# Earlier transpose and copy of the packed parameter columns at the start of the tensor and vector streams

A Trainium2 kernel in raw Bass, reviewed for correctness before it was run.

## The reference

~~~python
import jax, jax.numpy as jnp
from jax import lax
import numpy as np
D_MODEL = 1024
BATCH = 1
SEQ = 512
DEPTH = 2
CONV_WIDTH = D_MODEL // 2
LRU_WIDTH = D_MODEL // 2
LRU_HEADS = 8
LRU_HEAD_DIM = LRU_WIDTH // LRU_HEADS
LRU_C = 8.0
SHORT_CONV_W = 3
REC_CONV_W = 4
IN_AB = 3 * CONV_WIDTH + 2 * LRU_WIDTH
MIX_AB = CONV_WIDTH + LRU_WIDTH
N_HEADS = 16
HEAD_DIM = D_MODEL // N_HEADS
ATTN_WIDTH = N_HEADS * HEAD_DIM
ROT_DIM = HEAD_DIM // 4
ROPE_THETA = 500000.0
DILATED_PATTERNS = ((128, 1), (512, 4), (2048, 16))
QUERY_BLOCK = 64
N_EXPERTS = 16
N_GROUPS = 4
EXPERTS_PER_GROUP = N_EXPERTS // N_GROUPS
TOP_K = 2
EXPERT_FF = D_MODEL // 2
DISPATCH_BLOCK = 128
N_EVEN = (DEPTH + 1) // 2
N_ODD = DEPTH // 2
EPS = 1e-6
NEG_INF = -1e30
kernel_name = "hybrid_conv_lru_dilated_attn_grouped_moe_encoder"
def rmsnorm(x, g):
    xf = x.astype(jnp.float32)
    y = xf * lax.rsqrt(jnp.mean(xf * xf, axis=-1, keepdims=True) + EPS)
    return (y * g.astype(jnp.float32)).astype(x.dtype)
def modulate(h, shift, scale):
    return h * (1 + scale[:, None, :]) + shift[:, None, :]
def depthwise_conv(u, w, left):
    K = w.shape[0]
    S = u.shape[1]
    up = jnp.pad(u, ((0, 0), (left, K - 1 - left), (0, 0)))
    out = up[:, 0:S] * w[0]
    for k in range(1, K):
        out = out + up[:, k:k + S] * w[k]
    return out
def _linear_recurrence_combine(e1, e2):
    a1, b1 = e1
    a2, b2 = e2
    return a1 * a2, a2 * b1 + b2
def rglru(xr, wa, ba, wx, bx, lam, reverse):
    Bz, S, C = xr.shape
    xh = xr.reshape(Bz, S, LRU_HEADS, LRU_HEAD_DIM)
    r = jax.nn.sigmoid(jnp.einsum('bshi,hij->bshj', xh, wa).reshape(Bz, S, C) + ba).astype(jnp.float32)
    i = jax.nn.sigmoid(jnp.einsum('bshi,hij->bshj', xh, wx).reshape(Bz, S, C) + bx).astype(jnp.float32)
    log_a = -LRU_C * r * jax.nn.softplus(-lam.astype(jnp.float32))
    a = jnp.exp(log_a)
    mult = jnp.sqrt(-jnp.expm1(2.0 * log_a))
    b = xr.astype(jnp.float32) * i * mult
    _, h = lax.associative_scan(_linear_recurrence_combine, (a, b), axis=1, reverse=reverse)
    return h
def conv_lru_mixer(h, w_in, conv_a_w, conv_b_w, conv_b_b, lru_wa, lru_ba, lru_wx, lru_bx, lru_lambda, w_out):
    z = h @ w_in
    cw, lw = CONV_WIDTH, LRU_WIDTH
    a_val = z[..., 0:cw]
    a_gb = z[..., cw:2 * cw]
    a_gc = z[..., 2 * cw:3 * cw]
    b_gate = z[..., 3 * cw:3 * cw + lw]
    b_in = z[..., 3 * cw + lw:3 * cw + 2 * lw]
    y_a = a_gb * depthwise_conv(a_gc * a_val, conv_a_w, 1)
    xr = depthwise_conv(b_in, conv_b_w, 1) + conv_b_b
    h_rec = (rglru(xr, lru_wa[0], lru_ba[0], lru_wx[0], lru_bx[0], lru_lambda[0], False)
             + rglru(xr, lru_wa[1], lru_ba[1], lru_wx[1], lru_bx[1], lru_lambda[1], True))
    y_b = jax.nn.gelu(b_gate) * h_rec.astype(h.dtype)
    return jnp.concatenate([y_a, y_b], axis=-1) @ w_out
def partial_rotary(t, positions):
    inv_freq = ROPE_THETA ** (-jnp.arange(0, ROT_DIM, 2, dtype=jnp.float32) / ROT_DIM)
    ang = positions.astype(jnp.float32)[..., None] * inv_freq
    cos = jnp.cos(ang)[:, :, None, :]
    sin = jnp.sin(ang)[:, :, None, :]
    tr = t[..., :ROT_DIM].astype(jnp.float32)
    t1, t2 = tr[..., :ROT_DIM // 2], tr[..., ROT_DIM // 2:]
    rot = jnp.concatenate([t1 * cos - t2 * sin, t2 * cos + t1 * sin], axis=-1)
    return jnp.concatenate([rot.astype(t.dtype), t[..., ROT_DIM:]], axis=-1)
def band_attention(q, k, v, radius):
    Bz, G, L, H, hd = q.shape
    qb = QUERY_BLOCK
    nb = -(-L // qb)
    Lp = nb * qb
    span = qb + 2 * radius
    qp = jnp.pad(q, ((0, 0), (0, 0), (0, Lp - L), (0, 0), (0, 0)))
    kp = jnp.pad(k, ((0, 0), (0, 0), (radius, radius + Lp - L), (0, 0), (0, 0)))
    vp = jnp.pad(v, ((0, 0), (0, 0), (radius, radius + Lp - L), (0, 0), (0, 0)))
    kidx = jnp.arange(nb)[:, None] * qb + jnp.arange(span)[None, :]
    kb = kp[:, :, kidx]
    vb = vp[:, :, kidx]
    qblk = qp.reshape(Bz, G, nb, qb, H, hd)
    qpos = jnp.arange(nb)[:, None] * qb + jnp.arange(qb)[None, :]
    kpos = kidx - radius
    valid = ((jnp.abs(qpos[:, :, None] - kpos[:, None, :]) <= radius)
             & (kpos[:, None, :] >= 0) & (kpos[:, None, :] < L))
    s = jnp.einsum('bgnqhd,bgnkhd->bgnhqk', qblk, kb).astype(jnp.float32) * (hd ** -0.5)
    s = jnp.where(valid[:, None], s, NEG_INF)
    m = jnp.max(s, axis=-1, keepdims=True)
    p = jnp.exp(s - m)
    den = jnp.sum(p, axis=-1, keepdims=True)
    o = jnp.einsum('bgnhqk,bgnkhd->bgnqhd', p, vb.astype(jnp.float32)) / jnp.swapaxes(den, 3, 4)
    lse = jnp.swapaxes((m + jnp.log(den))[..., 0], 3, 4)
    o = o.reshape(Bz, G, Lp, H, hd)[:, :, :L]
    lse = lse.reshape(Bz, G, Lp, H)[:, :, :L]
    return o, lse
def dilated_attention(q, k, v):
    Bz, S, H, hd = q.shape
    outs, lses = [], []
    for (w, d) in DILATED_PATTERNS:
        radius = w // (2 * d)
        def to_sub(t):
            return t.reshape(Bz, S // d, d, H, hd).transpose(0, 2, 1, 3, 4)
        o, lse = band_attention(to_sub(q), to_sub(k), to_sub(v), radius)
        outs.append(o.transpose(0, 2, 1, 3, 4).reshape(Bz, S, H, hd))
        lses.append(lse.transpose(0, 2, 1, 3).reshape(Bz, S, H))
    wts = jax.nn.softmax(jnp.stack(lses, axis=-1), axis=-1)
    return jnp.einsum('bshp,pbshd->bshd', wts, jnp.stack(outs, axis=0))
def dilated_attn_mixer(h, positions, w_qkv, w_o):
    Bz, S, _ = h.shape
    qkv = (h @ w_qkv).reshape(Bz, S, 3, N_HEADS, HEAD_DIM)
    q = partial_rotary(qkv[:, :, 0], positions)
    k = partial_rotary(qkv[:, :, 1], positions)
    v = qkv[:, :, 2]
    o = dilated_attention(q, k, v).astype(h.dtype)
    return o.reshape(Bz, S, ATTN_WIDTH) @ w_o
def grouped_moe(h, router_w, router_bias, w_gate, w_up, w_down):
    Bz, S, D = h.shape
    T = Bz * S
    hf = h.reshape(T, D)
    scores = jax.nn.sigmoid((hf @ router_w).astype(jnp.float32))
    biased = scores + router_bias.astype(jnp.float32)
    grouped = biased.reshape(T, N_GROUPS, EXPERTS_PER_GROUP)
    group_score = jnp.sum(lax.top_k(grouped, 2)[0], axis=-1)
    best_group = jnp.argmax(group_score, axis=-1)
    in_group = (jnp.arange(N_EXPERTS) // EXPERTS_PER_GROUP)[None, :] == best_group[:, None]
    _, top_idx = lax.top_k(jnp.where(in_group, biased, -jnp.inf), TOP_K)
    top_s = jnp.take_along_axis(scores, top_idx, axis=-1)
    top_w = top_s / jnp.sum(top_s, axis=-1, keepdims=True)
    n_assign = T * TOP_K
    e_flat = top_idx.reshape(-1)
    w_flat = top_w.reshape(-1)
    tok_flat = jnp.arange(n_assign, dtype=jnp.int32) // TOP_K
    order = jnp.argsort(e_flat)
    e_sorted = e_flat[order]
    counts = jnp.zeros((N_EXPERTS,), jnp.int32).at[e_flat].add(1)
    padded = ((counts + DISPATCH_BLOCK - 1) // DISPATCH_BLOCK) * DISPATCH_BLOCK
    start = jnp.cumsum(counts) - counts
    pend = jnp.cumsum(padded)
    pstart = pend - padded
    dest = pstart[e_sorted] + (jnp.arange(n_assign, dtype=jnp.int32) - start[e_sorted])
    cap = n_assign + N_EXPERTS * DISPATCH_BLOCK
    n_blocks = cap // DISPATCH_BLOCK
    slot_tok = jnp.full((cap,), T, jnp.int32).at[dest].set(tok_flat[order])
    slot_w = jnp.zeros((cap,), jnp.float32).at[dest].set(w_flat[order])
    block_start = jnp.arange(n_blocks, dtype=jnp.int32) * DISPATCH_BLOCK
    block_expert = jnp.minimum(jnp.searchsorted(pend, block_start, side='right'), N_EXPERTS - 1)
    hpad = jnp.concatenate([hf, jnp.zeros((1, D), hf.dtype)], axis=0)
    xs = hpad[slot_tok].reshape(n_blocks, DISPATCH_BLOCK, D)
    def expert_block(args):
        xb, e = args
        return (jax.nn.silu(xb @ w_gate[e]) * (xb @ w_up[e])) @ w_down[e]
    yb = lax.map(expert_block, (xs, block_expert)).reshape(cap, D)
    out = jnp.zeros((T + 1, D), jnp.float32).at[slot_tok].add(yb.astype(jnp.float32) * slot_w[:, None])
    return out[:T].reshape(Bz, S, D).astype(h.dtype)
def setup_inputs(seed: int = 0) -> dict:
    key = jax.random.key(seed)
    ks = iter(jax.random.split(key, 32))
    nrm = lambda shape, scale: jax.random.normal(next(ks), shape, jnp.float32) * scale
    x = nrm((BATCH, SEQ, D_MODEL), 1.0)
    c = nrm((BATCH, D_MODEL), 1.0)
    offset = jax.random.randint(next(ks), (BATCH, 1), 0, 1024, dtype=jnp.int32)
    positions = (jnp.arange(SEQ, dtype=jnp.int32)[None, :] + offset).astype(jnp.int32)
    mod_w = nrm((DEPTH, D_MODEL, 6 * D_MODEL), 0.5 * D_MODEL ** -0.5)
    mod_b = nrm((DEPTH, 6 * D_MODEL), 0.02)
    norm_mix_g = 1.0 + nrm((DEPTH, D_MODEL), 0.02)
    norm_ffn_g = 1.0 + nrm((DEPTH, D_MODEL), 0.02)
    final_norm_g = 1.0 + nrm((D_MODEL,), 0.02)
    w_in_ab = nrm((N_EVEN, D_MODEL, IN_AB), D_MODEL ** -0.5)
    conv_a_w = nrm((N_EVEN, SHORT_CONV_W, CONV_WIDTH), SHORT_CONV_W ** -0.5)
    conv_b_w = nrm((N_EVEN, REC_CONV_W, LRU_WIDTH), REC_CONV_W ** -0.5)
    conv_b_b = nrm((N_EVEN, LRU_WIDTH), 0.02)
    lru_wa = nrm((N_EVEN, 2, LRU_HEADS, LRU_HEAD_DIM, LRU_HEAD_DIM), LRU_HEAD_DIM ** -0.5)
    lru_ba = nrm((N_EVEN, 2, LRU_WIDTH), 0.02)
    lru_wx = nrm((N_EVEN, 2, LRU_HEADS, LRU_HEAD_DIM, LRU_HEAD_DIM), LRU_HEAD_DIM ** -0.5)
    lru_bx = nrm((N_EVEN, 2, LRU_WIDTH), 0.02)
    u = jax.random.uniform(next(ks), (N_EVEN, 2, LRU_WIDTH), jnp.float32, 0.9, 0.999)
    s_lam = u ** (1.0 / LRU_C)
    lru_lambda = jnp.log(s_lam) - jnp.log1p(-s_lam)
    w_out_ab = nrm((N_EVEN, MIX_AB, D_MODEL), MIX_AB ** -0.5)
    w_qkv = nrm((N_ODD, D_MODEL, 3 * ATTN_WIDTH), D_MODEL ** -0.5)
    w_o = nrm((N_ODD, ATTN_WIDTH, D_MODEL), ATTN_WIDTH ** -0.5)
    router_w = nrm((D_MODEL, N_EXPERTS), D_MODEL ** -0.5)
    router_bias = nrm((N_EXPERTS,), 0.01)
    expert_w_gate = nrm((DEPTH, N_EXPERTS, D_MODEL, EXPERT_FF), D_MODEL ** -0.5)
    expert_w_up = nrm((DEPTH, N_EXPERTS, D_MODEL, EXPERT_FF), D_MODEL ** -0.5)
    expert_w_down = nrm((DEPTH, N_EXPERTS, EXPERT_FF, D_MODEL), EXPERT_FF ** -0.5)
    return {"x": x, "c": c, "positions": positions, "mod_w": mod_w, "mod_b": mod_b,
            "norm_mix_g": norm_mix_g, "norm_ffn_g": norm_ffn_g, "final_norm_g": final_norm_g,
            "w_in_ab": w_in_ab, "conv_a_w": conv_a_w, "conv_b_w": conv_b_w, "conv_b_b": conv_b_b,
            "lru_wa": lru_wa, "lru_ba": lru_ba, "lru_wx": lru_wx, "lru_bx": lru_bx,
            "lru_lambda": lru_lambda, "w_out_ab": w_out_ab, "w_qkv": w_qkv, "w_o": w_o,
            "router_w": router_w, "router_bias": router_bias, "expert_w_gate": expert_w_gate,
            "expert_w_up": expert_w_up, "expert_w_down": expert_w_down}
def reference(x, c, positions, mod_w, mod_b, norm_mix_g, norm_ffn_g, final_norm_g,
              w_in_ab, conv_a_w, conv_b_w, conv_b_b, lru_wa, lru_ba, lru_wx, lru_bx,
              lru_lambda, w_out_ab, w_qkv, w_o, router_w, router_bias,
              expert_w_gate, expert_w_up, expert_w_down):
    cs = jax.nn.silu(c)
    for l in range(DEPTH):
        mod = cs @ mod_w[l] + mod_b[l]
        sh1, sc1, g1, sh2, sc2, g2 = jnp.split(mod, 6, axis=-1)
        h = modulate(rmsnorm(x, norm_mix_g[l]), sh1, sc1)
        if l % 2 == 0:
            j = l // 2
            y = conv_lru_mixer(h, w_in_ab[j], conv_a_w[j], conv_b_w[j], conv_b_b[j], lru_wa[j], lru_ba[j],
                               lru_wx[j], lru_bx[j], lru_lambda[j], w_out_ab[j])
        else:
            j = l // 2
            y = dilated_attn_mixer(h, positions, w_qkv[j], w_o[j])
        x = x + g1[:, None, :] * y
        h = modulate(rmsnorm(x, norm_ffn_g[l]), sh2, sc2)
        x = x + g2[:, None, :] * grouped_moe(h, router_w, router_bias,
                                             expert_w_gate[l], expert_w_up[l], expert_w_down[l])
    return rmsnorm(x, final_norm_g)
_drawn_inputs = setup_inputs
def setup_inputs(seed=0):
    import zlib
    import numpy as np
    out = dict(_drawn_inputs(seed))
    spreads = {}
    factors = {'final_norm_g': 2.895, 'lru_ba': 8.0, 'lru_bx': 4.738}
    for name, (base, spread) in spreads.items():
        noise = np.random.default_rng([zlib.crc32(name.encode()), seed]).standard_normal(out[name].shape)
        drawn = base * np.exp(spread * noise) if base else spread * noise
        out[name] = __import__('jax').numpy.asarray(drawn.astype(out[name].dtype))
    for name, factor in factors.items():
        out[name] = (out[name] * factor).astype(out[name].dtype)
    return out
~~~

## The kernel before

This version passed the check below.

Parts that the change does not touch are left out, as marked.

~~~python
from contextlib import ExitStack
import numpy as np
import concourse.bass as bass
from concourse import mybir
ALU = mybir.AluOpType
ACT = mybir.ActivationFunctionType
AX_X = mybir.AxisListType.X
F32 = mybir.dt.float32
BF16 = mybir.dt.bfloat16
I32 = mybir.dt.int32
U32 = mybir.dt.uint32
F32R = mybir.dt.float32r
P = 128
D = 1024
S = 512
TT = S // P
KT = D // P
HALF = 512
LRU_TILES = 4
HEADS, HD = 16, 64
ROT = 8
NE, NG, EPG = 16, 4, 4
FF = 512
FT = FF // P
MAX_OVER = 2 * S // P - 1
NBLK = NE + MAX_OVER
WIDE = NBLK + NBLK % 2
RING = 6
MOD_RING = 4
MOD_SLICES = KT
LAYERS = 2
PARTS = 6
EPS = 1e-6
NEG = -1.0e30
NO_TOKEN = 1 << 20
ROPE_THETA = 500000.0
MAGIC = 12582912.0
LSPAN = (TT - 1) * P + S
# ... lines 39 to 58 left out
def build(nc, ctx, a, out):
    def small(name, shape, dt=F32):
        return ctx.enter_context(nc.sbuf_tensor(name, shape, dt))
    def twins(name, shape):
        with nc.sbuf_tensor(name, shape, F32) as plain:
# ... lines 64 to 66 left out
    def sem(name):
        sems[name] = ctx.enter_context(nc.semaphore(name))
        return sems[name]
    UNIT = 512
    X = small("x_res", [P, TT, D])
# ... lines 72 to 74 left out
    LC = small("log_count", [P, LSPAN])
# ... lines 76 to 78 left out
    ps = ctx.enter_context(nc.psum_tensor("ps", [P, 8, HALF], F32))
# ... lines 80 to 88 left out
    BD = G[:, 2:4, :].rearrange("p g (x o) -> p (g x) o", o=P)
# ... lines 90 to 105 left out
    Q = R[:, 0:8, :].rearrange("p (t h) n -> p t (h n)", h=2)
    OT = R[:, 0:8, :]
    QT = R[:, 8:16, :]
    K = modr[:, :, :].rearrange("p (t h) n -> p t (h n)", h=2)
    KTR = HT
    V = XN
    xnorm = [modr[:, :, :].rearrange("p (t h) n -> p t (h n)", h=2) if s == 1 else XN for s in range(2 * LAYERS + 1)]
    prob = [modr[:, i, :] for i in range(8)]
    rots = [G[:, i // 2, (i % 2) * HALF:(i % 2) * HALF + HALF] for i in range(4)]
    PT_SLOT = (3, 4)
    probT = [[ring[:, slot, par * TT:(par + 1) * TT, :] for par in range(2)] for slot in PT_SLOT]
    ident = small("ident", [P, P])
    ones = small("ones", [P, P])
    before = small("before", [P, P], BF16)
    ones_b = small("ones_b", [P, P], BF16)
    rows = small("param_rows", [56, P])
    cols = small("param_cols", [P, 56])
    cT = small("c_t", [P, KT])
    cs = small("c_silu", [P, KT])
    gcols = small("norm_gains", [P, LAYERS, 2, KT])
    mbc = small("mod_b_cols", [P, LAYERS * PARTS, KT])
    AB = small("mod_ab", [P, LAYERS * 2, 2, KT])
    rw = small("router_w", [P, KT, NE])
    rb = small("router_b", [P, NE])
    lru = small("lru_consts", [P, 6, 8])
    hbias = small("half_bias", [P, 16])
    dec = small("decay", [P, 2, 8])
    stats = small("stats", [P, 4, TT])
    eps = small("eps", [P, 1])
    posi = small("pos_i", [P, TT], I32)
    posf = small("pos_f", [P, TT])
    invf = small("inv_freq", [P, ROT])
    rope = small("rope", [P, 6, TT * ROT])
    mx = small("row_max", [P, 64])
    nmx = small("neg_max", [P, 64])
    ssum = small("row_sum", [P, 64])
    rsum = small("row_rcp", [P, 64])
    e_id = small("expert_id", [P, NE])
    g_id = small("group_id", [P, NE])
    em15 = small("over_base", [P, NE])
    k_id = small("over_id", [P, MAX_OVER])
    tok1 = small("token_id_plus_1", [P, TT])
    b_id = small("block_id", [P, WIDE])
    p_id = small("place_id", [P, P])
    slot_tok = small("slot_token", [P, WIDE], I32)
    gpad = small("group_pad", [P, TT, 8])
    mx8 = small("max8", [P, TT, 8])
    ix8 = small("index8", [P, TT, 8], U32)
    comb_w = small("combine_w", [P, 2, TT])
    yrow = small("y_row", [P, 2, TT], I32)
    ytmp = small("block_and_place_i", [P, 2, 2 * TT], I32)
    yplace = small("block_and_place", [P, 2, 2 * TT])
    empty = small("slot_empty", [P, WIDE])
    dst = small("dest", [P, 2, TT])
    info = small("over_info", [P, 8], I32)
    hot = small("hot_b", [P, TT, NE], BF16)
    idx = [small(f"gather_idx{i}", [P, 1], I32) for i in range(2)]
    xn_dram = nc.dram_tensor("xn_rows", [S, D], F32, kind="Internal").ap()
    y_dram = nc.dram_tensor("y_rows", [NBLK * P, D], F32, kind="Internal").ap()
    x_loaded = sem("x_loaded")
    params_loaded, c_loaded = sem("params_loaded"), sem("c_loaded")
    bd_loaded = sem("bd_loaded")
    g_bias_loaded = [sem(f"g_bias_loaded{i}") for i in range(4)]
    slab_filled = [sem(f"slab_filled{i}") for i in range(RING)]
    mod_filled = [sem(f"mod_filled{i}") for i in range(MOD_RING)]
    mod_early = [sem(f"mod_early{i}") for i in range(MOD_RING)]
    mod_used = sem("mod_used")
    dve_step, act_step, pool_step = sem("dve_step"), sem("act_step"), sem("pool_step")
    consts_ready = sem("consts_ready")
    bd_zeroed = sem("bd_zeroed")
    mask_base = sem("mask_base")
    mask_ready = sem("mask_ready")
    cs_ready = sem("cs_ready")
    cols_turned = sem("cols_turned")
    cols_ready = sem("cols_ready")
    lam_abs, lam_exp = sem("lam_abs"), sem("lam_exp")
    angle_ready, rope_ready = sem("angle_ready"), sem("rope_ready")
    dec_ready = sem("dec_ready")
    x_ready = sem("x_ready")
    rms_ready = sem("rms_ready")
    xn_ready = sem("xn_ready")
    xn_turned = sem("xn_turned")
    ht_act, ht_dve = sem("ht_act"), sem("ht_dve")
    acc_ready, mod_reduced, mod_done = sem("acc_ready"), sem("mod_reduced"), sem("mod_done")
    z_ready, z_act, z_dve = sem("z_ready"), sem("z_act"), sem("z_dve")
    xr_ready, gate_ready, gate_read = sem("xr_ready"), sem("gate_ready"), sem("gate_read")
    m_ready, mult_ready, scan_done = sem("m_ready"), sem("mult_ready"), sem("scan_done")
    mix_ready = sem("mix_ready")
    y_ready = sem("y_ready")
    logit_ready, score_ready = sem("logit_ready"), sem("score_ready")
    hot_ready, rank_ready, route_ready = sem("hot_ready"), sem("rank_ready"), sem("route_ready")
    xn_stored, place_ready, slots_summed, slots_ready = sem("xn_stored"), sem("place_ready"), sem("slots_summed"), sem("slots_ready")
    xs_filled = [sem("xs_filled0"), sem("xs_filled1")]
    xs_turned, xst_act, xst_dve = sem("xs_turned"), sem("xst_act"), sem("xst_dve")
    high_ready, low_ready = [sem("gate_high"), sem("up_high")], [sem("gate_low"), sem("up_low")]
    xs_high_ready, xst_turned, xst_split = sem("xs_high_ready"), sem("xst_turned"), sem("xst_split")
    gate_done, up_done, silu_done = sem("gate_done"), sem("up_done"), sem("silu_done")
    hid_ready, hid_turned, hidt_ready = sem("hid_ready"), sem("hid_turned"), sem("hidt_ready")
    down_done, yb_ready = sem("down_done"), sem("yb_ready")
    yb_stored = [sem("yb_stored0"), sem("yb_stored1")]
    turn_seen = sem("turn_seen")
    y_zeroed = sem("y_zeroed")
    comb_filled = [sem(f"comb_filled{t}") for t in range(TT)]
    over = [{n: sem(f"over{l}_{n}") for n in ("wg", "wu", "wd", "xs", "turned", "xst", "gu", "silu", "hid", "hidt_in", "hidt", "down", "yb", "stored", "step", "gate")}
            for l in range(LAYERS)]
    qkv_high, qkv_low, qkv_chunk = sem("qkv_high"), sem("qkv_low"), sem("qkv_chunk")
    ht_full, ht_high_act, ht_high_dve = sem("ht_full"), sem("ht_high_act"), sem("ht_high_dve")
    qkv_ready, qkv_act, qkv_dve = sem("qkv_ready"), sem("qkv_act"), sem("qkv_dve")
    rot_ready, qt_turned, kt_turned, qt_ready, kt_ready = (sem(n) for n in ("rot_ready", "qt_turned", "kt_turned", "qt_ready", "kt_ready"))
    s_ready, max_ready, p_ready, p_turned = sem("s_ready"), sem("max_ready"), sem("p_ready"), sem("p_turned")
    rcp_ready, p_scaled = sem("rcp_ready"), sem("p_scaled")
    pt_act, pt_dve, av_ready = sem("pt_act"), sem("pt_dve"), sem("av_ready")
    ot_act, ot_dve = sem("ot_act"), sem("ot_dve")
    fg_loaded = sem("fg_loaded")
    final_ready, out_stored = sem("final_ready"), sem("out_stored")
    fills = [0] * RING
    place = {}
    def plan(name, slot, times=1):
        fills[slot] += 1
        place[name] = (slot, fills[slot])
        fills[slot] += times - 1
    for g in range(5):
        plan(("in", g), g)
    plan(("out", 0), 5)
    plan(("out", 1), 0)
    EXP_SLOT = {(c, par): (1 + 3 * par + c) % RING for c in range(3) for par in range(2)}
    for l in range(LAYERS):
        if l == 1:
            for w in range(6):
                plan(("qkv", w), (4, 5, 0)[w % 3])
            plan(("o", 0), 5)
            plan(("o", 1), 0)
        for (c, par), slot in EXP_SLOT.items():
            plan(("exp", l, c, par), slot, NE // 2)
    HT_HIGH_SLOT, QKV_HIGH_SLOT, MOD1_SLOT = 1, 2, 3
    QKV_SLICES = (6, 6, 4, 6, 4, 6)
    def slab(name):
        return ring[:, place[name][0], :, :]
    def wait_slab(eng, name, turn=0):
        slot, times = place[name]
        eng.wait_ge(slab_filled[slot], turn * 16 + 16 * times)
    def split_of(l, c, par, chunk):
        kts = slice(chunk * KT // 2, (chunk + 1) * KT // 2)
        return slab(("exp", l, c, par))[:, kts, :], w_high[l][c][:, kts, :], w_low(l, c, par)[:, kts, :]
# ... lines 250 to 255 left out
    IN_ORDER = [4, 3, 2, 0, 1]
    MOD_SPLIT = 8
    EARLY = 2 * MOD_SLICES
    UNITS = 8 * TT
    LAG = 3
    AV_LAG = TT + LAG + 1
# ... lines 262 to 276 left out
    N_PARAMS = 12
# ... lines 278 to 285 left out
    def _(sp):
# ... lines 287 to 331 left out
        def stream_experts(l):
# ... lines 333 to 372 left out
            with sp.If(n_over > 0):
                load_over(0, "wd", 2)
                sp.sem_inc(o["stored"], 16)
            store(NE - 2, 0)
            if l == 0:
# ... lines 378 to 381 left out
            with sp.Fori(0, MAX_OVER) as k:
# ... lines 383 to 387 left out
                with sp.If(k < n_over):
                    sp.wait_ge(o["yb"], k + 1)
                    sp.dma_start(y_dram[bass.ds((k + NE) * P, P), :], ybuf[0]).then_inc(o["stored"], 16)
                    sp.wait_ge(o["stored"], (k + 2) * 16)
                    sp.sem_inc(turn_seen, 1)
            for par in range(2):
                sp.wait_ge(yb_stored[par], 16 * (NE // 2) * (l + 1))
# ... lines 395 to 421 left out
    def _(gp):
        link = Link(gp, pool_step)
        link(gp.memset(ident[:, :], 0.0))
        link(gp.affine_select(out=ident[:, :], in_=ident[:, :], compare_op=ALU.not_equal, fill=1.0, base=0, pattern=[[-1, P]], channel_multiplier=1))
        link(gp.memset(ones[:, :], 1.0))
        link(gp.memset(BD, 0.0))
        gp.sem_inc(bd_zeroed, 1)
        link(gp.memset(ones_b[:, :], 1.0))
        link(gp.memset(eps[:, :], EPS))
# ... lines 431 to 442 left out
        link(gp.memset(gpad[:, :, :], NEG))
        gp.sem_inc(consts_ready, 1)
        gp.wait_ge(mask_base, 1)
        rep = LSPAN // P
# ... lines 447 to 450 left out
        for i, radius in ((1, 256), (2, 64)):
# ... lines 452 to 454 left out
            link(gp.tensor_tensor(LC[:, :], LC[:, :], part, ALU.add))
        gp.sem_inc(mask_ready, 1)
        zeros = R[:, 8:10, :].rearrange("p a n -> p (a n)")
        gp.wait_ge(scan_done, LRU_TILES)
# ... lines 459 to 463 left out
        def gathers(l):
# ... lines 465 to 469 left out
            def gather(col, buf, done):
                link(gp.tensor_copy(idx[buf][:, :], slot_tok[:, bass.ds(col, 1)]))
                gp.sem_inc(turn_seen, 1)
                gp.indirect_dma_start(out=xs[buf], out_offset=None, in_=xn_dram,
                                      in_offset=bass.IndirectOffsetOnAxis(ap=idx[buf][:, 0:1], axis=0),
# ... lines 475 to 477 left out
            with gp.Fori(0, NE // 2 - 1) as i:
                link.enter_loop(i, 0, 2)
                for par in range(2):
                    gp.wait_ge(xs_turned, 2 * i + (par + e0 + 1))
                    gp.sem_inc(turn_seen, 1)
                    gather(2 * i + (par + 2), par, xs_filled[par])
                link.leave_loop(0, NE // 2 - 1)
# ... lines 485 to 488 left out
            def gather_over(k):
                gp.tensor_copy(idx[0][:, :], slot_tok[:, bass.ds(k + NE, 1)]).then_inc(o["step"], 1)
                gp.wait_ge(o["step"], k + 1)
                gp.sem_inc(turn_seen, 1)
                gp.indirect_dma_start(out=xs[0], out_offset=None, in_=xn_dram,
                                      in_offset=bass.IndirectOffsetOnAxis(ap=idx[0][:, 0:1], axis=0),
# ... lines 495 to 497 left out
            with gp.Fori(0, MAX_OVER - 1) as k:
                with gp.If(k + 1 < n_over):
                    gp.wait_ge(o["turned"], k + 1)
                    gp.sem_inc(turn_seen, 1)
                    gather_over(k + 1)
            for par in range(2):
                gp.wait_ge(yb_stored[par], 16 * (NE // 2) * (l + 1))
            gp.sem_inc(turn_seen, 1)
            with gp.If(n_over > 0):
                gp.wait_ge(o["stored"], n_over * 16 + 16)
                gp.sem_inc(turn_seen, 1)
            for t in range(TT):
                for j in range(2):
# ... lines 511 to 519 left out
    def _(act):
        link = Link(act, act_step)
        def load(dst_ap, src):
            act.dma_start(dst_ap, src).then_inc(params_loaded, 16)
        with nc.allow_non_contiguous_dma(reason="512 positions, once"):
            act.dma_start(cT[:, :], a["c"][0].rearrange("(p k) -> p k", k=KT)).then_inc(c_loaded, 16)
# ... lines 526 to 529 left out
            load(gcols[:, :, 1, :], a["norm_ffn_g"].rearrange("l (p k) -> p l k", k=KT))
            load(rows[0:12, :], a["conv_a_w"][0].rearrange("k (j n) -> (k j) n", n=P))
            load(rows[12:28, :], a["conv_b_w"][0].rearrange("k (j n) -> (k j) n", n=P))
            load(rows[28:32, :], a["conv_b_b"][0].rearrange("(j n) -> j n", n=P))
            load(rows[32:40, :], a["lru_ba"][0].rearrange("d (j n) -> (d j) n", n=P))
            load(rows[40:48, :], a["lru_bx"][0].rearrange("d (j n) -> (d j) n", n=P))
            load(rows[48:56, :], a["lru_lambda"][0].rearrange("d (j n) -> (d j) n", n=P))
            load(posi[:, :], a["positions"][0].rearrange("(t p) -> p t", p=P))
            load(rw[:, :, :], a["router_w"].rearrange("(p k) e -> p k e", k=KT))
# ... lines 539 to 587 left out
        for j in range(LRU_TILES):
# ... lines 589 to 592 left out
            for d in range(2):
# ... lines 594 to 596 left out
                if d == 1:
                    act.sem_inc(gate_read, 1)
                link(act.activation(av[d], th[d], ACT.Exp, bias=dec[:, 0, c:c + 1], scale=dec[:, 0, c:c + 1]))
                act.activation(th[d], th[d], ACT.Tanh, bias=dec[:, 1, c:c + 1], scale=dec[:, 1, c:c + 1]).then_inc(m_ready, 1)
# ... lines 601 to 725 left out
    def _(v):
        link = Link(v, dve_step)
        ts, tt_, stt = v.tensor_scalar, v.tensor_tensor, v.scalar_tensor_tensor
        def mod_acc(n, m0, count):
# ... lines 730 to 737 left out
                ins.then_inc(mod_used, 1)
                v.wait_ge(mod_used, g + 1)
            if m0 + count == MOD_SLICES:
                v.sem_inc(acc_ready, 1)
        def mod_take(n):
            l, q = part_of(n)
            v.wait_ge(mod_reduced, n + 1)
            if q in (2, 5):
                g = 2 * l + q // 5
                v.wait_ge(g_bias_loaded[g], 16)
                link(tt_(G[:, g, 0:HALF], ps[:, 6, :], G[:, g, 0:HALF], ALU.add))
                tt_(G[:, g, HALF:D], ps[:, 7, :], G[:, g, HALF:D], ALU.add).then_inc(mod_done, 1)
            else:
                w = 2 * l + q // 3
                if q % 3 == 0:
                    tt_(AB[:, w, 1, :], ps[:, 7, 0:KT], mbc[:, n, :], ALU.add).then_inc(mod_done, 1)
                else:
                    link(tt_(AB[:, w, 0, :], ps[:, 7, 0:KT], mbc[:, n, :], ALU.add))
                    stt(AB[:, w, 0, :], AB[:, w, 0, :], 1.0, gcols[:, l, q // 3, :], ALU.add, ALU.mult).then_inc(mod_done, 1)
            v.wait_ge(mod_done, n + 1)
        def scale_x(s, t):
            v.wait_ge(rms_ready, TT * s + t + 1)
            r = stats[:, 2, t:t + 1]
            link(v.reciprocal(r, stats[:, 1, t:t + 1]))
            if s < 4:
                ts(xnorm[s][:, t, :], X[:, t, :], r, None, ALU.mult).then_inc(xn_ready, 1)
            else:
                if t == 0:
                    v.wait_ge(fg_loaded, 16)
                stt(XN[:, t, :], X[:, t, :], r, G[:, 0, :], ALU.mult, ALU.mult).then_inc(final_ready, 1)
        def take_ht(s, t):
            v.wait_ge(xn_turned, TT * s + t + 1)
            for kt in range(4, KT):
                ins = ts(HT[:, kt, t * P:(t + 1) * P], ps[:, 2 * t + 1, (kt - 4) * P:(kt - 3) * P], AB[:, s, 0, kt:kt + 1], AB[:, s, 1, kt:kt + 1], ALU.mult, ALU.add)
            if s != 2:
                ins.then_inc(ht_dve, 1)
                return
            cut = slice(t * P, (t + 1) * P)
            ins.then_inc(ht_full, 1)
            v.wait_ge(ht_full, t + 1)
            v.tensor_copy(ht_high[:, 4:8, cut], HT[:, 4:8, cut]).then_inc(ht_high_dve, 1)
            v.wait_ge(ht_high_dve, t + 1)
            v.wait_ge(ht_high_act, t + 1)
            tt_(HT_r[:, :, cut], HT[:, :, cut], ht_high[:, :, cut].bitcast(F32), ALU.subtract).then_inc(ht_dve, 1)
        v.wait_ge(cs_ready, 1)
        mod_acc(0, 0, 8)
        v.wait_ge(consts_ready, 1)
        mi = mlow
        mtmp = mflt[:, 3, :].bitcast(I32)
        m16, m4 = mflt[:, 0, :], mflt[:, 1, :]
        link(ts(mtmp, mi, 15, None, ALU.bitwise_and))
        link(ts(m16, mtmp, 0, None, ALU.is_equal))
        link(ts(mtmp, mi, 3, None, ALU.bitwise_and))
        link(ts(m4, mtmp, 0, None, ALU.is_equal))
        L2, L3 = 8.0 * float(np.log(2.0)), 8.0 * float(np.log(3.0))
        f2 = mflt[:, 2, :]
        t3 = mflt[:, 3, :]
        link(ts(f2, m16, L3 - L2, None, ALU.mult))
        link(stt(f2, m4, L2, f2, ALU.mult, ALU.add))
        link(ts(t3, m4, -NEG, NEG, ALU.mult, ALU.add))
        link(stt(t3, m16, L2, t3, ALU.mult, ALU.add))
        link(tt_(f2, f2, t3, ALU.subtract))
        link(ts(m16, m16, -NEG, NEG, ALU.mult, ALU.add))
        link(tt_(m4, t3, m16, ALU.subtract))
        v.sem_inc(mask_base, 1)
        for t in range(TT):
            scale_x(0, t)
            mod_acc(1, 2 * t, 2)
        v.wait_ge(params_loaded, 16 * N_PARAMS)
        mod_take(0)
        mod_take(1)
        v.wait_ge(xn_turned, 2)
        for kt in range(4, KT):
            if kt == KT - 1:
                v.wait_ge(xn_turned, TT)
            ts(HT[:, kt, :], ps[:, kt, :], AB[:, 0, 0, kt:kt + 1], AB[:, 0, 1, kt:kt + 1], ALU.mult, ALU.add).then_inc(ht_dve, 1)
        link(v.tensor_copy(posf[:, :], posi[:, :]))
        ang, nn, red, co = (rope[:, i, :] for i in range(4))
        as3 = lambda x: x.rearrange("p (t r) -> p t r", r=ROT)
        link(tt_(as3(ang), posf[:, :].unsqueeze(2).to_broadcast([P, TT, ROT]), invf[:, :].unsqueeze(1).to_broadcast([P, TT, ROT]), ALU.mult))
        link(ts(nn, ang, float(1.0 / (2.0 * np.pi)), MAGIC, ALU.mult, ALU.add))
        link(ts(nn, nn, -MAGIC, None, ALU.add))
        two_pi = 2.0 * np.pi
        c1 = 6.28125
        c2 = float(np.float32(int((two_pi - c1) * 2 ** 20) / 2 ** 20))
        c3 = float(two_pi - c1 - c2)
        link(stt(red, nn, -c1, ang, ALU.mult, ALU.add))
        link(stt(red, nn, -c2, red, ALU.mult, ALU.add))
        link(stt(red, nn, -c3, red, ALU.mult, ALU.add))
        link(ts(red, red, 3.1415925, -3.1415925, ALU.min, ALU.max))
        link(ts(co, red, -1.0, None, ALU.mult))
        link(tt_(co, co, red, ALU.max))
        link(ts(co, co, -1.0, float(np.pi / 2), ALU.mult, ALU.add))
        v.sem_inc(angle_ready, 1)
        v.wait_ge(cols_turned, 1)
        link(v.tensor_copy(cols[:, :], ps[:, 7, 64:120]))
        v.sem_inc(cols_ready, 1)
        link(ts(hbias[:, :], cols[:, 32:48], 0.5, None, ALU.mult))
        lam = cols[:, 48:56]
        link(ts(lru[:, 0, :], lam, -1.0, None, ALU.mult))
        link(tt_(lru[:, 0, :], lru[:, 0, :], lam, ALU.max))
        v.sem_inc(lam_abs, 1)
        v.wait_ge(lam_exp, 1)
        e_, s_, t_, y_ = lru[:, 1, :], lru[:, 2, :], lru[:, 3, :], lru[:, 4, :]
        link(ts(s_, e_, 2.0, None, ALU.add))
        link(v.reciprocal(s_, s_))
        link(tt_(s_, s_, e_, ALU.mult))
        link(tt_(t_, s_, s_, ALU.mult))
        link(ts(y_, t_, 1.0 / 17.0, None, ALU.mult))
        for k in range(15, 1, -2):
            link(stt(y_, y_, 1.0 / k, t_, ALU.add, ALU.mult))
        link(stt(y_, y_, 1.0, s_, ALU.add, ALU.mult))
        link(ts(t_, lam, -1.0, 0.0, ALU.mult, ALU.max))
        link(stt(t_, y_, 2.0, t_, ALU.mult, ALU.add))
        link(ts(dec[:, 0, :], t_, -4.0, None, ALU.mult))
        ts(dec[:, 1, :], t_, 4.0, None, ALU.mult).then_inc(dec_ready, 1)
        def col(i):
            return cols[:, i:i + 1]
        def conv_b(j):
            v.wait_ge(z_act, j + 1)
            u, x = u_in, xr[j]
            w = lambda k: col(12 + 4 * k + j)
            link(ts(x, u, w(1), col(28 + j), ALU.mult, ALU.add))
            link(stt(x[:, 1:S], u[:, 0:S - 1], w(0), x[:, 1:S], ALU.mult, ALU.add))
            link(stt(x[:, 0:S - 1], u[:, 1:S], w(2), x[:, 0:S - 1], ALU.mult, ALU.add))
            stt(x[:, 0:S - 2], u[:, 2:S], w(3), x[:, 0:S - 2], ALU.mult, ALU.add).then_inc(xr_ready, 1)
            v.wait_ge(xr_ready, j + 1)
        def gates_in(j):
            for d in range(2):
                v.wait_ge(m_ready, 4 * j + d + 1)
                link(tt_(tmp0, av[d], av[d], ALU.mult))
                stt(th[d], tmp0, 1.0, th[d], ALU.add, ALU.mult).then_inc(mult_ready, 1)
                v.wait_ge(mult_ready, 4 * j + d + 1)
                link(stt(ti[d], ti[d], 1.0, xr[j], ALU.add, ALU.mult))
        def gates_out(j):
            for d in range(2):
                v.wait_ge(m_ready, 4 * j + 2 + d + 1)
                link(tt_(ti[d], ti[d], th[d], ALU.mult))
                if d == 0:
                    x0, x1, o_ = av[0], ti[0], th[0]
                else:
                    x0, x1, o_ = av[1][:, ::-1], ti[1][:, ::-1], th[1][:, ::-1]
                v.tensor_tensor_scan(o_, x0, x1, 0.0, ALU.mult, ALU.add).then_inc(mult_ready, 1)
                v.wait_ge(mult_ready, 4 * j + 2 + d + 1)
            link(tt_(tmp0, th[0], th[1], ALU.add))
            v.sem_inc(scan_done, 1)
            tt_(mixT[:, LRU_TILES + j, :], mixT[:, LRU_TILES + j, :], tmp0, ALU.mult).then_inc(mix_ready, 1)
            v.wait_ge(mix_ready, j + 1)
        def val(j):
            t = 12 + j
            v.wait_ge(z_ready, t + 1)
            v.wait_ge(z_act, 8 + j + 1)
            m = mixT[:, j, :]
            tt_(m, ps[:, z_bank(t), :], m, ALU.mult).then_inc(z_dve, 1)
            v.wait_ge(z_dve, j + 1)
            c_ = xr[j]
            w = lambda k: col(4 * k + j)
            link(ts(c_, m, w(1), None, ALU.mult))
            link(stt(c_[:, 1:S], m[:, 0:S - 1], w(0), c_[:, 1:S], ALU.mult, ALU.add))
            link(stt(c_[:, 0:S - 1], m[:, 1:S], w(2), c_[:, 0:S - 1], ALU.mult, ALU.add))
        def gb(j):
            t = 16 + j
            v.wait_ge(z_ready, t + 1)
            tt_(mixT[:, j, :], ps[:, z_bank(t), :], xr[j], ALU.mult).then_inc(z_dve, 1)
        conv_b(0)
        conv_b(1)
# ... lines 904 to 1137 left out
        def rotate(z, n):
# ... lines 1139 to 1149 left out
            link(tt_(z2, r4[2], r4[3], ALU.add))
            v.sem_inc(rot_ready, 1)
        v.wait_ge(rope_ready, 2)
        summed = 0
# ... lines 1154 to 1167 left out
                low_qkv(w + 1, 0)
            dest = (Q, K, V)[w // 2]
            for t in (1, 3):
                v.wait_ge(qkv_ready, 4 * w + t + 1)
                v.tensor_copy(dest[:, t, (w % 2) * HALF:(w % 2) * HALF + HALF], ps[:, (4 * w + t) % 6, :]).then_inc(qkv_dve, 1)
                if t == 1:
                    summed = sum_slices(QKV_SLICES[w] - QKV_SLICES[w] // 2)
        mod_take(LAYERS * PARTS - 2)
        mod_take(LAYERS * PARTS - 1)
        for hp in range(8):
            v.wait_ge(kt_turned, hp + 1)
            v.tensor_copy(KTR[:, hp, :], ps[:, (2 * hp + 1) % 8, :]).then_inc(kt_ready, 1)
        def score_step(n):
            u, par = n // 2, n % 2
            it = u % TT
            v.wait_ge(s_ready, n + 1)
            if n >= 8:
                v.wait_ge(p_turned, n - 7)
            lc = LC[:, (TT - 1 - it) * P:(TT - 1 - it) * P + S]
            v.tensor_tensor_reduce(prob[n % 8], ps[:, 2 * (u % 2) + par, :], lc, -(HD ** -0.5), 3.0e38, ALU.add, ALU.min, nmx[:, n:n + 1]).then_inc(max_ready, 1)
        def invert_sums(u):
            v.wait_ge(p_ready, 2 * u + 2)
            v.reciprocal(rsum[:, 2 * u:2 * u + 2], ssum[:, 2 * u:2 * u + 2]).then_inc(rcp_ready, 1)
        def take_pt(u):
            hp, it = u // TT, u % TT
            v.wait_ge(p_turned, 2 * u + 2)
            if hp >= 2 and it == 0:
                v.wait_ge(av_ready, hp - 1)
            v.tensor_copy(probT[hp % 2][1][:, :, it * P:(it + 1) * P], ps[:, 5, :].rearrange("p (j q) -> p j q", q=P)).then_inc(pt_dve, 1)
        def take_ot(hp):
            v.wait_ge(av_ready, hp + 1)
            v.tensor_copy(OT[:, hp, :], ps[:, 7, :]).then_inc(ot_dve, 1)
        v.wait_ge(mask_ready, 1)
        v.wait_ge(kt_turned, 8)
        for i in range(4 * 7 + AV_LAG + 1):
            if i < UNITS:
                score_step(2 * i)
                score_step(2 * i + 1)
            if 0 <= i - 1 < UNITS:
                invert_sums(i - 1)
            if 0 <= i - LAG < UNITS:
                take_pt(i - LAG)
            if i >= AV_LAG + 5 and (i - AV_LAG - 5) % 8 == 0:
                take_ot((i - AV_LAG - 1) // 4)
        take_ot(7)
        experts(1)
    @block.tensor
    def _(pe):
        def turn_x(s, t):
            pe.wait_ge(xn_ready, TT * s + t + 1)
            for kt in range(KT):
                ins = pe.transpose(ps[:, 2 * t + kt // 4, (kt % 4) * P:(kt % 4 + 1) * P], xnorm[s][:, t, kt:D:KT], ident[:, :])
            ins.then_inc(xn_turned, 1)
        def wait_ht(s, t=TT - 1):
            pe.wait_ge(ht_act, TT * s + t + 1)
            pe.wait_ge(ht_dve, TT * s + t + 1)
        def mod_reduce(n):
            l, q = part_of(n)
            if n:
                pe.wait_ge(mod_done, n)
            pe.wait_ge(acc_ready, n + 1)
            if q in (2, 5):
                for h in range(2):
                    ins = pe.matmul(ps[:, 6 + h, :], ones[:, :], acc[n % 2][:, h * HALF:h * HALF + HALF], start=True, stop=True)
            else:
                for kt in range(KT):
                    ins = pe.matmul(ps[:, 7, kt:kt + 1], acc[n % 2][:, kt:D:KT], ones[:, 0:1], start=True, stop=True)
            ins.then_inc(mod_reduced, 1)
        pe.wait_ge(consts_ready, 1)
        mod_reduce(0)
        def turn_x_block(t, kt):
            return pe.transpose(ps[:, kt, t * P:(t + 1) * P], xnorm[0][:, t, kt:D:KT], ident[:, :])
        for t in range(TT):
            pe.wait_ge(xn_ready, t + 1)
            for kt in range(KT - 1):
                ins = turn_x_block(t, kt)
        ins.then_inc(xn_turned, 2)
        mod_reduce(1)
        pe.wait_ge(mod_done, 2)
        for t in range(TT):
            ins = turn_x_block(t, KT - 1)
        ins.then_inc(xn_turned, 2)
        pe.wait_ge(ht_dve, TT)
        pe.wait_ge(params_loaded, 16 * N_PARAMS)
        pe.transpose(ps[:, 7, 64:120], rows[0:56, :], ident[0:56, 0:56]).then_inc(cols_turned, 1)
        def z_tile(t):
            g, j = t // 4, t % 4
            if j == 0:
                wait_slab(pe, ("in", g))
            if 6 <= t < 14:
                pe.wait_ge(z_act, t - 1)
            elif 14 <= t < 18:
                pe.wait_ge(gate_read, LRU_TILES)
            elif t >= 18:
                pe.wait_ge(z_dve, t - 17)
            for kt in range(KT):
                if t == 0:
                    pe.wait_ge((ht_act, ht_dve)[kt // 4], kt % 4 + 1)
                ins = pe.matmul(ps[:, z_bank(t), :], slab(("in", g))[:, kt, j * P:(j + 1) * P], HT[:, kt, :], start=(kt == 0), stop=(kt == KT - 1))
            ins.then_inc(z_ready, 1)
        def gate_products(j):
            pe.wait_ge(z_act, LRU_TILES)
            pe.wait_ge(xr_ready, j + 1)
            if j:
                pe.wait_ge(gate_read, j)
            for d in range(2):
                for w in range(2):
                    ins = pe.matmul(ps[:, 2 * d + w, :], BD[:, (d * 2 + w) * LRU_TILES + j, :], xr[j], start=True, stop=True)
            ins.then_inc(gate_ready, 1)
        pe.wait_ge(bd_loaded, 16 * 8)
        reduce_after = {5: 2, 8: 3, 11: 4, 14: 5, 17: 6}
        for t in range(20):
            z_tile(t)
            if t in (4, 6, 8, 10):
                gate_products((t - 4) // 2)
            if t in reduce_after:
                mod_reduce(reduce_after[t])
        def project(l, t, half):
            lhs, order = ((mixT, (4, 5, 6, 7, 0, 1, 2, 3)), (OT, range(KT)))[l]
            name = (("out", "o")[l], half)
            wait_slab(pe, name)
            for i, kt in enumerate(order):
                ins = pe.matmul(ps[:, 2 * t + half, :], lhs[:, kt, t * P:(t + 1) * P], slab(name)[:, kt, :], start=(i == 0), stop=(i == KT - 1))
            ins.then_inc(y_ready, 1)
        pe.wait_ge(mix_ready, LRU_TILES)
        pe.wait_ge(z_dve, 8)
        def experts(l):
            s = 2 * l + 1
            e0 = l * NE
            def logits(t):
                wait_ht(s, t)
                for kt in range(KT):
                    ins = pe.matmul(ps[:, 0, t * NE:(t + 1) * NE], HT[:, kt, t * P:(t + 1) * P], rw[:, kt, :], start=(kt == 0), stop=(kt == KT - 1))
                ins.then_inc(logit_ready, 1)
            for t in range(TT):
                if l == 0 and t == 3:
                    pe.wait_ge(mod_done, MOD_SPLIT)
                project(l, t, 0)
                if t:
                    turn_x(s, t - 1)
                project(l, t, 1)
                if l == 0 and t == 0:
                    mod_reduce(MOD_SPLIT - 1)
                if t:
                    logits(t - 1)
            turn_x(s, TT - 1)
            logits(TT - 1)
            pe.wait_ge(hot_ready, TT * (l + 1))
            for t in range(TT):
                for t0 in range(t + 1):
                    pe.matmul(ps[:, 1, t * NE:(t + 1) * NE], before[:, :] if t0 == t else ones_b[:, :], hot[:, t0, :], start=(t0 == 0), stop=(t0 == t))
            for t in range(TT):
                ins = pe.matmul(ps[:, 1, TT * NE:(TT + 1) * NE], ones_b[:, :], hot[:, t, :], start=(t == 0), stop=(t == TT - 1))
            ins.then_inc(rank_ready, 1)
# ... lines 1322 to 1325 left out
            def turn_xs(buf, done):
                for kt in range(KT):
                    ins = pe.transpose(ps[:, kt // 4, (kt % 4) * P:(kt % 4 + 1) * P], xs[buf][:, kt:D:KT], ident[:, :])
                ins.then_inc(done, 1)
            def product(w, bank, done):
# ... lines 1331 to 1340 left out
            def turn_hid(done):
                for f in range(FT):
                    ins = pe.transpose(ps[:, 4, f * P:(f + 1) * P], hid[:, f * P:(f + 1) * P], ident[:, :])
                ins.then_inc(done, 1)
            def down(w, done):
# ... lines 1346 to 1411 left out
        for w in range(6):
            for chunk in range(2):
                pe.wait_ge(qkv_low, 2 * w + chunk + 1)
                _, top, rest = qkv_split_of(w, chunk)
                for t in range(TT):
                    i = 4 * w + t
                    cut = slice(t * P, (t + 1) * P)
                    if w == 0 and chunk == 0:
                        pe.wait_ge(ht_dve, TT * 2 + t + 1)
                    if i >= 6 and chunk == 0:
                        pe.wait_ge(qkv_dve if t % 2 else qkv_act, (i - 6) // 2 + 1)
# ... lines 1423 to 1438 left out
        for hp in range(8):
            if hp >= 4:
                pe.wait_ge(qt_ready, hp - 3)
            for t in range(TT):
                ins = pe.transpose(ps[:, (2 * hp) % 8, t * P:(t + 1) * P], Q[:, t, hp * P:(hp + 1) * P], ident[:, :])
            ins.then_inc(qt_turned, 1)
            if hp >= 4:
                pe.wait_ge(kt_ready, hp - 3)
            for t in range(TT):
                ins = pe.transpose(ps[:, (2 * hp + 1) % 8, t * P:(t + 1) * P], K[:, t, hp * P:(hp + 1) * P], ident[:, :])
            ins.then_inc(kt_turned, 1)
        def scores(u):
# ... lines 1451 to 1456 left out
        def turn_probs(u):
            for par in range(2):
# ... lines 1459 to 1462 left out
                for jt in range(TT):
                    ins = pe.transpose(ps[:, 4 + par, jt * P:(jt + 1) * P], prob[n % 8][:, jt * P:(jt + 1) * P], ident[:, :])
                ins.then_inc(p_turned, 1)
        def weigh(hp):
# ... lines 1467 to 1487 left out
_INS = ["x", "c", "positions", "mod_w", "mod_b", "norm_mix_g", "norm_ffn_g", "final_norm_g", "w_in_ab", "conv_a_w",
        "conv_b_w", "conv_b_b", "lru_wa", "lru_ba", "lru_wx", "lru_bx", "lru_lambda", "w_out_ab", "w_qkv", "w_o",
        "router_w", "router_bias", "expert_w_gate", "expert_w_up", "expert_w_down"]
def kernel(**inputs):
# ... lines 1492 to 1495 left out
    for name in _INS:
        arr = np.ascontiguousarray(inputs[name])
        arrays[f"in_{name}_dram"] = arr
        args[name] = nc.dram_tensor(f"in_{name}_dram", arr.shape, mybir.dt.from_np(arr.dtype), kind="ExternalInput").ap()
    out = nc.dram_tensor("out_dram", (1, S, D), F32, kind="ExternalOutput").ap()
# ... lines 1501 to 1504 left out
~~~

## The change

The packed parameter rows are turned into per-partition columns at the very start of the tensor engine's stream, as soon as the constants and parameter loads have arrived. The vector engine copies the columns out of PSUM before it takes the first modulation results. The tensor engine then no longer stops for all of the vector engine's HT tiles before the first input projection. A semaphore that announced the columns is dropped.

~~~diff
--- before.py
+++ after.py
@@ -176,9 +176,8 @@
     mask_base = sem("mask_base")
     mask_ready = sem("mask_ready")
     cs_ready = sem("cs_ready")
     cols_turned = sem("cols_turned")
-    cols_ready = sem("cols_ready")
     lam_abs, lam_exp = sem("lam_abs"), sem("lam_exp")
     angle_ready, rope_ready = sem("angle_ready"), sem("rope_ready")
     dec_ready = sem("dec_ready")
     x_ready = sem("x_ready")
@@ -803,8 +802,10 @@
         for t in range(TT):
             scale_x(0, t)
             mod_acc(1, 2 * t, 2)
         v.wait_ge(params_loaded, 16 * N_PARAMS)
+        v.wait_ge(cols_turned, 1)
+        link(v.tensor_copy(cols[:, :], ps[:, 7, 64:120]))
         mod_take(0)
         mod_take(1)
         v.wait_ge(xn_turned, 2)
         for kt in range(4, KT):
@@ -828,11 +829,8 @@
         link(ts(co, red, -1.0, None, ALU.mult))
         link(tt_(co, co, red, ALU.max))
         link(ts(co, co, -1.0, float(np.pi / 2), ALU.mult, ALU.add))
         v.sem_inc(angle_ready, 1)
-        v.wait_ge(cols_turned, 1)
-        link(v.tensor_copy(cols[:, :], ps[:, 7, 64:120]))
-        v.sem_inc(cols_ready, 1)
         link(ts(hbias[:, :], cols[:, 32:48], 0.5, None, ALU.mult))
         lam = cols[:, 48:56]
         link(ts(lru[:, 0, :], lam, -1.0, None, ALU.mult))
         link(tt_(lru[:, 0, :], lru[:, 0, :], lam, ALU.max))
@@ -1233,8 +1231,10 @@
                 for kt in range(KT):
                     ins = pe.matmul(ps[:, 7, kt:kt + 1], acc[n % 2][:, kt:D:KT], ones[:, 0:1], start=True, stop=True)
             ins.then_inc(mod_reduced, 1)
         pe.wait_ge(consts_ready, 1)
+        pe.wait_ge(params_loaded, 16 * N_PARAMS)
+        pe.transpose(ps[:, 7, 64:120], rows[0:56, :], ident[0:56, 0:56]).then_inc(cols_turned, 1)
         mod_reduce(0)
         def turn_x_block(t, kt):
             return pe.transpose(ps[:, kt, t * P:(t + 1) * P], xnorm[0][:, t, kt:D:KT], ident[:, :])
         for t in range(TT):
@@ -1246,11 +1246,8 @@
         pe.wait_ge(mod_done, 2)
         for t in range(TT):
             ins = turn_x_block(t, KT - 1)
         ins.then_inc(xn_turned, 2)
-        pe.wait_ge(ht_dve, TT)
-        pe.wait_ge(params_loaded, 16 * N_PARAMS)
-        pe.transpose(ps[:, 7, 64:120], rows[0:56, :], ident[0:56, 0:56]).then_inc(cols_turned, 1)
         def z_tile(t):
             g, j = t // 4, t % 4
             if j == 0:
                 wait_slab(pe, ("in", g))
~~~

## The check

The check is the build for the chip, then a run in the instruction-level simulator with its race detector on. The run must end, and the outputs must be finite and agree with the reference within bounds. The ways it can end:

A. it passes
B. a data race: two accesses to the same memory (SBUF, PSUM or DRAM) that nothing orders, a PSUM bank conflict among them
C. a semaphore race: a wait that different increments can meet, or an increment or clear that is not ordered with a wait and can change what the wait sees
D. deadlock or hang: instructions wait on each other for ever, whether the build finds the cycle, the simulator stops, or the run times out
E. NaN or inf turns up in an output or on the way
F. wrong values: finite, but they differ from the reference by more than the check allows
G. a read of memory that was never written or still holds another tile's data, or an access out of bounds
H. the build refuses the kernel: no space, an operand or instruction that the hardware rules do not allow, or a check of the builder such as low-precision accumulation
I. the chip stops the program with an error

## The review, before the run

**Deadlock.** The new PE prefix waits for `consts_ready` from GpSimd and `params_loaded`, raised by loads that ACT issues at the head of its stream. Neither needs PE. DVE's new `v.wait_ge(cols_turned, 1)` needs only that prefix. `cols_turned` has one increment and one wait, so no cycle appears.

**Inputs of the transpose.** `rows[0:56, :]` is filled by six loads counted in `16 * N_PARAMS`, and `ident` is covered by `consts_ready`. The shape is [56,128] into [128,56], as before.

**Removed `pe.wait_ge(ht_dve, TT)`.** `z_tile(0)` waits for `ht_act` or `ht_dve` up to `kt % 4 + 1` before each matmul, so all of HT is still covered before tile 1. Its first matmul now needs only `ht_act >= 1`. That is safe if `z_bank(0)` is bank 0, which ACT evacuates first. The waits in `z_tile` and the `gate_products` banks suggest tiles 0 to 3 use banks 0 to 3, although `z_bank` is not shown.

**Removed `cols_ready`.** No shown line waits for it. A hidden use would break the build, but that is unlikely.

**Consumers of `cols`.** `hbias`, `lam` and the conv weights are later on DVE, after a linked copy.

**PSUM bank 7, the least trusted place.** Among its uses in the new order are:
- PE transpose to `ps[:, 7, 64:120]`, which raises `cols_turned`.
- PE `mod_reduce(0)`, eight matmuls to `ps[:, 7, kt:kt+1]`, gated only by `acc_ready >= 1`.
- DVE copy of `ps[:, 7, 64:120]`, gated by `cols_turned >= 1`.
- DVE `mod_take(0)`, which waits for `mod_reduced >= 1`.
- PE `mod_reduce(1)`, gated by `mod_done >= 1` and so after the copy.
- PE `turn_x_block(t, 7)`, gated by `mod_done >= 2` and so also after the copy.

The last three are ordered. The pair `mod_reduce(0)` and the copy is not.

DVE raises `acc_ready` to 1 at the end of `mod_acc(0, 0, 8)`, long before the copy, so PE need not wait for the copy. The copy waits for the transpose, not for `mod_reduced`, which DVE first waits for inside `mod_take(0)`, one line later. `scale_x` waits on ACT's RMS, and `mod_acc(1, ...)` appears to depend on DMA slabs. No shown line brings PE progress past `mod_reduce(0)` back to DVE before the copy.

Columns 0:8 and 64:120 are disjoint bytes, but all 128 partitions of one 2 KiB bank are involved. The Trainium skill's "PSUM — Partial Sum Buffer" page says a TensorE write and a VectorE read in the same bank and quadrant collide even at different addresses, and asks for a guard by bank.

A bad schedule is easy to build. If the parameter loads are the last event, `acc_ready` is already 2. PE then goes straight from the transpose into eight matmuls, while DVE wakes on `cols_turned` and reads the bank. On a usual schedule DVE's mask work and `scale_x` delay the copy well past `mod_reduce(0)`. Only a detector that looks at ordering rather than timing is sure to see it.

The old code had no such pair: the transpose came after `mod_done >= 2` and `ht_dve >= TT`, and the next bank-7 write needed `acc_ready >= 3`, which follows the copy in DVE order. Waiting for `mod_reduced >= 1` before the copy, or placing the copy after `mod_take(0)`'s wait, would close the gap.

**Written bits and values.** `start=True` in `mod_reduce(0)` clears bits over the bank, not data. The existing eight-column reduce already reads columns whose bits later matmuls cleared. If no collision occurs, the values are unchanged.

Chances: A 25%, B 66%, C 2%, D 1%, E 1%, F 1%, G 1%, H 2%, I 1%.

Forecast: B

## The result

The version failed with a data race.

~~~text
PsumBankConflict: PSUM bank conflict (core 0): DVE READ(ps) and the earlier PE WRITE(ps) both use PSUM bank 7, partitions 0-31, and nothing orders them: the earlier instruction is PE instruction #9 and engine DVE is only synchronized with PE instructions through #1. Two engines may not access one 2048-byte PSUM bank within the same 32-partition quadrant at the same time, reads included and whether or not their bytes overlap (here partitions 0-127 on PE and 0-127 on DVE): the bank is one single-ported RAM per partition and the hardware does not arbitrate. On trn2 the NEFF runs to completion and NRT reports TRAINIUM_NC_ERROR_TYPE_PSUM_COLLISION (NRT_EXEC_COMPLETED_WITH_ERR, code 1004), a colliding read can return corrupted data and a colliding Activation or DVE write is mostly dropped; measured for every pairing of a PE write, an Activation read or write and a DVE read or write in one block, clean across quadrants and across banks. Order the two with a semaphore wait, or put them on different banks. (neuron-cc's scheduler fences such pairs, in a pass concourse does not run; Tile serializes the accesses to each PSUM bank.)
Prior Instruction I-4572 :  PE Matmult out=[dt.float32@ps_set+3591:[[4096, 128], [1, 1]]] in=[dt.float32@ones_set:[[128, 128], [1, 1]], dt.float32@scratch_set+6151:[[8192, 128], [8, 128]]] start_tensor_calc=True stop_tensor_calc=True tile_size=(128, 128) tile_position=(0, 0)  update:S[mod_reduced]++1
Current Instruction I-2328 : DVE TensorCopy wait:S[cols_turned]>=1 out=[dt.float32@param_cols_set:[[56, 128], [1, 56]]] in=[dt.float32@ps_set+3648:[[4096, 128], [1, 56]]]  update:S[dve_step]++1
~~~

## The repair

A later version passed the same check. Against the failing version:

~~~diff
--- before.py
+++ after.py
@@ -798,18 +798,19 @@
         link(tt_(f2, f2, t3, ALU.subtract))
         link(ts(m16, m16, -NEG, NEG, ALU.mult, ALU.add))
         link(tt_(m4, t3, m16, ALU.subtract))
         v.sem_inc(mask_base, 1)
         for t in range(TT):
             scale_x(0, t)
             mod_acc(1, 2 * t, 2)
         v.wait_ge(params_loaded, 16 * N_PARAMS)
         v.wait_ge(cols_turned, 1)
+        v.wait_ge(mod_reduced, 1)
         link(v.tensor_copy(cols[:, :], ps[:, 7, 64:120]))
         mod_take(0)
         mod_take(1)
         v.wait_ge(xn_turned, 2)
         for kt in range(4, KT):
             if kt == KT - 1:
                 v.wait_ge(xn_turned, TT)
             ts(HT[:, kt, :], ps[:, kt, :], AB[:, 0, 0, kt:kt + 1], AB[:, 0, 1, kt:kt + 1], ALU.mult, ALU.add).then_inc(ht_dve, 1)
         link(v.tensor_copy(posf[:, :], posi[:, :]))
~~~

## Why

**The fault.** The change puts two accesses to PSUM bank 7 side by side with nothing between them. On PE, the moved `pe.transpose(ps[:, 7, 64:120], rows[0:56, :], ...)` is now directly followed by `mod_reduce(0)`. That call issues eight matmuls to `ps[:, 7, kt:kt + 1]`. On DVE, the copy `link(v.tensor_copy(cols[:, :], ps[:, 7, 64:120]))` now stands one line before `mod_take(0)`.

The copy's guard is `v.wait_ge(cols_turned, 1)`, and `cols_turned` is raised by the transpose. That orders the copy after the transpose and after nothing later on PE.

In the other direction, `mod_reduce(0)` skips the `mod_done` wait because `n` is 0. It waits only for `acc_ready >= 1`. DVE raises that at the end of `mod_acc(0, 0, 8)`, far ahead of the copy in DVE order. So neither engine waits for the other around this pair.

**The message, counted.** The transpose is PE instruction #1. With `KT` = 8, the matmuls of `mod_reduce(0)` are #2 to #9. The tool names #9 as the earlier write and says DVE is synchronized with PE only through #1.

The addresses agree. Bank 7 starts at element 7 × 512 = 3584. The write at 3591 is column 7, the last matmul (`kt` = 7), and it carries the update of `mod_reduced`. The read at 3648 is column 64. The bytes are disjoint; the bank and the partitions are shared, and that is what the tool objects to.

In the version before, the transpose came after `pe.wait_ge(mod_done, 2)` and `pe.wait_ge(ht_dve, TT)`, so `mod_reduce(0)` and `mod_reduce(1)` were finished when the columns were written. That version passed.

**The repair.** One line is added: `v.wait_ge(mod_reduced, 1)` before the copy. Only the last matmul of `mod_reduce(0)` can bring `mod_reduced` to 1. The Trainium skill's page "TensorE: Matmul & The Clock Gate" says matmuls complete in program order, so reaching 1 means that all eight have finished.

The other side needed no change. The next PE write to bank 7 is in `mod_reduce(1)`, behind `pe.wait_ge(mod_done, n)` with `n` = 1. DVE raises `mod_done` to 1 in `mod_take(0)`, after the copy in its own order. The copy is therefore fenced on both sides.

This is a cure, not a silenced check: the wait puts a real order between the two accesses. It adds no cycle, because the PE stream up to the end of `mod_reduce(0)` needs `consts_ready`, `params_loaded` and `acc_ready >= 1`, and DVE has by then waited for the first two and raised the third. It brings forward by a few lines the wait that `mod_take(0)` makes anyway. It also makes the `cols_turned` wait redundant for ordering, since the transpose precedes the matmuls on PE.

Moving the copy after the whole of `mod_take(0)` would not do the same. By then `mod_done` would have released `mod_reduce(1)`, which also writes bank 7 (not run).

**What the rest shows.** The dropped `cols_ready` and the dropped `pe.wait_ge(ht_dve, TT)` play no part. Both stay dropped in the version that passed.

The message says that nothing orders the two accesses. It does not show whether they overlapped in time in that run.

## On a chip

Yes, if the copy and the matmuls overlap in time: the Trainium skill's page "PSUM — Partial Sum Buffer" says a TensorE write and a VectorE read in one bank and quadrant collide even at disjoint columns, so `cols` could receive wrong values and the run would complete with status 1004, or, near the edge of the overlap, could give wrong data without that error. The tool's message says the same, that the hardware does not arbitrate. How often the two would overlap on a chip is not shown.

## The review in hindsight

The review forecast B and named the exact pair. The deciding step was to list uses of bank 7 in the new order and to ask for neighbouring pairs which line orders them. That left "The pair `mod_reduce(0)` and the copy is not."

It closed the tempting way out by noting that columns 0:8 and 64:120 are disjoint bytes but one bank. It also saw that the copy "waits for the transpose, not for `mod_reduced`". The first fix it offered, waiting for `mod_reduced >= 1` before the copy, is the line the repair added.

The weight left on A can be called high. Twenty-five percent went to a pass although no shown line ordered the pair and the check runs a race detector; part of `mod_acc` was not printed, which left some room for doubt. The remark that DVE's mask work and `scale_x` usually delay the copy is a guess about timing. It carries no weight against a detector that reported the pair because "nothing orders them", and the review itself said that a detector which looks at ordering is sure to see it.

## What to carry to other kernels

When an instruction that writes PSUM moves earlier in one engine's stream, list again every user of that bank on every engine in the new order, and find for each neighbouring pair the wait that orders it. Disjoint columns do not help: the unit is the bank and the 32-partition quadrant, reads included. A semaphore raised by the producer does not order the reader with anything that the producing engine issues after it. If that engine goes on to write the same bank, each later write must either be finished before the read, which is right only where it leaves the bytes to be read alone, or wait for the read.
